# A change to a kernel

A Trainium2 kernel in raw Bass. Each change is traced through the code before it is run; then its result is given, and at the end why.

## The inputs

From the reference program:

~~~python
D_MODEL = 2048
BATCH = 1
SEQ = 512
DEPTH = 1
CHUNK = 64
N_MEM = 256
RMS_EPS = 1e-5
NEG_INF = -1e30
A_HEAD_DIM = 64
A_WIDTH = D_MODEL // 4
A_HEADS = A_WIDTH // A_HEAD_DIM
A_PREV_CHUNKS = 8
A_MAX_REL = 128
B_HEAD_DIM = 64
B_WIDTH = D_MODEL // 2
B_HEADS = B_WIDTH // B_HEAD_DIM
B_LORA_W = 64
B_LORA_A = 64
B_LORA_V = 32
B_LORA_G = 160
B_GN_EPS = 64e-5
C_HEAD_DIM = 64
C_WIDTH = D_MODEL // 4
C_HEADS = C_WIDTH // C_HEAD_DIM
C_KV_HEADS = 2
C_KV_WIDTH = C_KV_HEADS * C_HEAD_DIM
C_WINDOW = 128
C_PREV_CHUNKS = C_WINDOW // CHUNK - 1
T5_BUCKETS = 32
T5_MAX_DIST = 128
MIX_WIDTH = A_WIDTH + B_WIDTH + C_WIDTH
X_HEADS = 4
X_HEAD_DIM = 128
X_WIDTH = X_HEADS * X_HEAD_DIM
D_FF = 4 * D_MODEL
B_SHIFT_SIZES = (B_WIDTH, B_WIDTH, B_WIDTH, B_LORA_W, B_LORA_A, B_LORA_G)
B_SHIFT_WIDTH = sum(B_SHIFT_SIZES)
B_SHIFT_SPLITS = [int(i) for i in np.cumsum(B_SHIFT_SIZES)[:-1]]
B_OFF = 3 * A_WIDTH
C_OFF = B_OFF + B_SHIFT_WIDTH
~~~

The reference program's inputs, by name, type and shape:

~~~text
x: float32 [1, 512, 2048]
mem: float32 [1, 256, 2048]
norm_mix: float32 [1, 2048]
w_in: float32 [1, 2048, 5664]
w_vres_down: float32 [0, 2048, 32]
w_out: float32 [1, 2048, 2048]
a_rel_bias: float32 [1, 257, 8]
rwkv_mu: float32 [1, 3360]
rwkv_mu_vres: float32 [0, 32]
rwkv_w0: float32 [1, 1024]
rwkv_w_up: float32 [1, 64, 1024]
rwkv_a0: float32 [1, 1024]
rwkv_a_up: float32 [1, 64, 1024]
rwkv_v0: float32 [0, 1024]
rwkv_v_up: float32 [0, 32, 1024]
rwkv_g_up: float32 [1, 160, 1024]
rwkv_k_k: float32 [1, 1024]
rwkv_k_a: float32 [1, 1024]
rwkv_r_k: float32 [1, 16, 64]
rwkv_ln_w: float32 [1, 1024]
rwkv_ln_b: float32 [1, 1024]
c_sinks: float32 [1, 8]
t5_bias: float32 [32, 8]
norm_x: float32 [1, 2048]
norm_mem: float32 [1, 2048]
x_wq: float32 [1, 2048, 512]
x_wk: float32 [1, 2048, 512]
x_wv: float32 [1, 2048, 512]
x_wo: float32 [1, 512, 2048]
norm_mlp: float32 [1, 2048]
mlp_w1: float32 [1, 2048, 8192]
mlp_w2: float32 [1, 8192, 2048]
norm_final: float32 [2048]
~~~

## The kernel

This version passes the check below. Parts that the changes do not touch are left out, as marked.

~~~python
from contextlib import ExitStack
import numpy as np
import concourse.bass as bass
from concourse import mybir
F32 = mybir.dt.float32
F32R = mybir.dt.float32r
ALU = mybir.AluOpType
ACT = mybir.ActivationFunctionType
P = 128
SEQ, D, N_MEM, D_FF = 512, 2048, 256, 8192
TT = SEQ // P
KT = D // P
L = 64
NC = SEQ // L
PAIRS = 8
A_TILES = 12
C_TILES = 6
QKV = A_TILES + C_TILES
UNITS = 8
RAW = 4
LORA_W, PAIR_W, REST_W = 288, 384, 512
SPL_IN, SPL = 3, 2
SPLIT_W = max(SPL_IN * 2 * PAIR_W, SPL * 2 * REST_W)
G_C = 1
G_PAIR = G_C + C_TILES // 3
G_A = G_PAIR + PAIRS
G_IN = G_A + A_TILES // 3
# ... lines 28 to 41 left out
MU_R, MU_K, MU_V, W0, A0, K_K, K_A, R_K, N_PRM = range(9)
HALF_W0, HALF_A0, ONE_MINUS_KA = range(3)
LEVELS = [2, 4, 8, 16]
B = 32
def hybrid_layer(nc, x, x_turned, mem_turned, gains, w_lora, w_pairs, w_rest, w_down, pair_prm, fin_prm, gup_tail, lora_mu,
                 a_line, c_line, sinks, norm_final, out):
    top = ExitStack()
    with top:
        def alloc(stack):
            return lambda name, shape, dt=F32: stack.enter_context(nc.sbuf_tensor(name, shape, dt))
# ... lines 52 to 57 left out
        w_hi = sb("w_hi", [P, SPLIT_W], F32R)
        w_lo = sb("w_lo", [P, SPLIT_W], F32R)
# ... lines 60 to 67 left out
        scr_y = nc.dram_tensor("scr_y", (PAIRS, P, SEQ), F32).ap()
        scr_qkv = nc.dram_tensor("scr_qkv", (QKV // 3, 3, P, SEQ), F32).ap()
        lay1, lay2, lay3 = ExitStack(), ExitStack(), ExitStack()
        s1 = alloc(lay1)
        x_t = s1("x_t", [P, KT, SEQ])
        x_sq = s1("x_sq", [P, 4, SEQ])
        x_sum = s1("x_sum", [P, SEQ])
        lay1.close()
# ... lines 76 to 89 stand in the diff
        g_pad = s2("g_pad", [P, NC, L + 1])
        g_last = s2("g_last", [P, 2, NC])
        z_s, u_s = s2("z_s", [P, L]), s2("u_s", [P, L])
        st_s, st_g = s2("state", [P, 2, L]), s2("state_decayed", [P, L])
        prm, prm2 = s2("prm", [P, N_PRM + P]), s2("prm2", [P, 3])
        fprm, gup2 = s2("fprm", [P, 2 + P]), s2("gup2", [P, P])
# ... lines 96 to 102 stand in the diff
        s2("gap_b", [P, 5 * L])
        pad = [s2(f"pad{i}", [P, 1 + SEQ]) for i in range(3)]
        bonus_v = s2("bonus_v", [P, 3, SEQ])
        cen2 = s2("cen2", [P, L])
        bonv = [bonus_v[:, i, :] for i in range(3)]
        m128 = bonus_v[:, :, :].rearrange("p a b -> p (a b)")[:, 0:10 * P].rearrange("p (i n) -> p i n", n=P)
        lay2.close()
        s3 = alloc(lay3)
        h = s3("h", [P, TT, D])
        m_tmp = ExitStack()
        s5 = alloc(m_tmp)
# ... lines 114 to 141 left out
        x_tmp.close()
        s6 = alloc(lay3)
        xq_t = s6("xq_t", [P, 4, SEQ])
        xv_tok = s6("xv_tok", [P, 2, 512])
        x_zero = s6("x_zero", [P, N_MEM])
        x_s, x_p, x_pT = s6("x_s", [P, 2, N_MEM]), s6("x_p", [P, 4, N_MEM]), s6("x_pT", [P, 2, N_MEM])
        x_c = s6("x_c", [P, 4, 4])
        relu_t = s6("relu_t", [P, 2, SEQ])
        inv_row = diag[:, :, :].rearrange("p a b -> p (a b)")
        lay3.close()
        s = {n: sem(n) for n in """
# ... lines 153 to 163 stand in the diff
            f_done r_done raw_done s_ready mh_done ml_done
            t_ready op_hi op_split op_used op_evac squares_done last_done last_root
            out_ready out_scaled out_stored
            """.split()}
        xt_in = [sem(f"xt_in{u}") for u in range(UNITS)]
        w_landed = [sem(f"w_landed{i}") for i in range(RAW)]
        b_landed = [sem(f"b_landed{i}") for i in range(4)]
        def part(c):
            return slice(c * L, (c + 1) * L)
        HALF = (slice(0, L), slice(L, P))
# ... lines 174 to 182 left out
        def bank(b):
            return ps[:, b, :]
# ... lines 185 to 192 left out
        def col(buf, i):
            return buf[:, i:i + 1]
# ... lines 195 to 199 left out
        def rest_slot(buf, u):
            return buf[:, u % SPL * 2 * REST_W:(u % SPL + 1) * 2 * REST_W]
# ... lines 202 to 240 left out
            return buf[:, slot, :, :].rearrange("p k n -> p (k n)")
        def att_steps(v):
            if v < 4:
                return []
# ... lines 245 to 251 stand in the diff
            return (0, P) if i == 0 else (P * (i - 1), 2 * P)
        def unit_of(n):
            t, i = n // 4, n % 4
            return (("A", t, i) + a_window(i)) if t < 4 else (("C", t, i) + c_window(i))
# ... lines 256 to 339 left out
        def _(pool):
            steps = [0]
            def step(ins):
                steps[0] += 1
                ins.then_inc(s["pool_step"], 1)
                pool.wait_ge(s["pool_step"], steps[0])
# ... lines 346 to 351 left out
            pool.dma_start(prm[:, :], pair_prm[0]).then_inc(s["prm_in"], 16)
# ... lines 353 to 368 left out
            for i, b in enumerate(LEVELS):
                level(m128[:, 3 + i, :], b)
            for dst, src in ((mk_up, 0), (mk_upi, 1)):
                for hf in HALF:
                    step(nc.gpsimd.tensor_copy(dst[hf, :], m128[hf, src, hf]))
            for k in range(4):
                rows = block_rows(k)
                step(nc.gpsimd.tensor_copy(eye_b[rows, :], ident[rows, rows]))
                step(nc.gpsimd.tensor_copy(mk_1[rows, :], m128[rows, 2, rows]))
                for i in range(len(LEVELS)):
                    step(nc.gpsimd.tensor_copy(mk_lev[rows, i, :], m128[rows, 3 + i, rows]))
# ... lines 380 to 390 stand in the diff
                step(nc.gpsimd.memset(pad[i][:, 0:1], 0.0))
            step(nc.gpsimd.memset(g_pad[:, :, 0:1], 1.0))
            pool.sem_inc(s["consts"], 1)
            for g in range(G_C, G_IN):
                (q, elem), _, (f, fin) = stages(g)
# ... lines 396 to 401 stand in the diff
                    pool.wait_ge(s["fprm_in"], 32 * (f + 1))
                    step(nc.gpsimd.tensor_scalar(yc[:, :], yc[:, :], col(fprm, 0), col(fprm, 1), ALU.mult, ALU.add))
                    step(nc.gpsimd.tensor_tensor(yc[:, :], yc[:, :], bonv[f % 3][:, :], ALU.add))
                    pool.wait_ge(s["gate_ev"], f + 1)
                    nc.gpsimd.tensor_tensor(yc[:, :], yc[:, :], gs[:, :], ALU.mult).then_inc(s["y_fin"], 1)
                    pool.wait_ge(s["y_fin"], f + 1)
                    pool.dma_start(scr_y[f], yc[:, :]).then_inc(s["y_stored"], 16)
                    if f < PAIRS - 1:
# ... lines 410 to 418 stand in the diff
                b, _ = qkv_block(g)
                if b is not None and g < G_IN - 1:
                    pool.wait_ge(s["in_evac"], 3 * (g + 1))
                    for m in range(3):
                        pool.dma_start(scr_qkv[b, m], pad[m][:, 1:1 + SEQ]).then_inc(s["qkv_stored"], 16)
            pool.dma_start(sink[:, :], sinks.to_broadcast([P, 8])).then_inc(s["sink_in"], 16)
            for t in range(8):
# ... lines 426 to 430 left out
                for half in range(2):
# ... lines 432 to 452 left out
                    if n == 7:
                        pool.wait_ge(s["y_lo"], PAIRS)
# ... lines 455 to 465 left out
        def _(act):
            def copy(dst, src, scale=1.0):
                return nc.scalar.activation(dst, src, ACT.Copy, scale=scale)
            def hi(slot, landed, dst, used):
                act.wait_ge(w_landed[slot], 16 * landed)
                if used is not None:
                    act.wait_ge(s["w_used"], used)
                copy(dst, w_raw[:, slot, 0:dst.shape[-1]]).then_inc(s["w_hi_done"], 1)
# ... lines 474 to 479 left out
            def square_sum(t, j, src, junk):
                nc.scalar.activation(junk, src, ACT.Square, accum_out=ssq[:, t, j:j + 1])
                act.drain()
# ... lines 483 to 486 left out
            def load_tables(func):
                nc.scalar.activation(tiny[:, :], ident[:, 0:1], func)
                act.drain()
# ... lines 490 to 494 left out
            def gained_hi(kt, gidx, dst, src):
                copy(dst[:, kt, :], src[:, kt, :], scale=gain[:, gidx, kt:kt + 1]).then_inc(s["norm_hi"], 1)
# ... lines 497 to 500 left out
            def squared(j, kt, dst, src):
                if kt >= 4:
                    act.wait_ge(s["sum_ready"], KT * j + kt - 3)
                nc.scalar.activation(dst[:, kt % 4, :], src[:, kt, :], ACT.Square).then_inc(s["sq_ready"], 1)
# ... lines 505 to 507 left out
            def turned_hi(k, nb, gidx, tile):
                for kt in range(4 * nb, 4 * nb + 4):
                    act.wait_ge(s["tr_mm"], KT * (k - 2) + kt + 1)
                    copy(tile(kt), bank(turn_bank(k, kt)), scale=gain[:, gidx, kt:kt + 1]).then_inc(s["norm_hi"], 1)
# ... lines 512 to 519 left out
                x_hi(n)
                hi_in(n)
            mem_hi = mid_hi[:, :, :].rearrange("p a (b n) -> p (a b) n", n=N_MEM)
            def position(p, g):
                (q, elem), _, (f, fin) = stages(g)
# ... lines 525 to 530 stand in the diff
                if p == 0 and elem:
                    act.wait_ge(s["small_prm"], q + 1)
                    act.wait_ge(s["zw_mm"], q + 1)
                    nc.scalar.activation(sg[:, :], bank(4), ACT.Tanh, scale=0.5,
                                         bias=col(prm2, HALF_W0)).then_inc(s["zw_ev"], 1)
                    act.wait_ge(s["za_mm"], q + 1)
                    nc.scalar.activation(aa[:, :], bank(5), ACT.Tanh, scale=0.5,
# ... lines 538 to 549 stand in the diff
                    copy(v_tok[par][:, :], bank(3)).then_inc(s["vtok_ev"], 1)
                if p == 4 and elem:
                    act.wait_ge(s["cum_ready"], q + 1)
                    nc.scalar.activation(g_pad[:, :, 1:1 + L], chunks(cs), ACT.Exp, scale=-LOGW).then_inc(s["g_ready"], 1)
                    nc.scalar.activation(g_inv[:, :], cs[:, :], ACT.Exp, scale=LOGW).then_inc(s["g_ready"], 1)
                if p == 5 and fin:
                    act.wait_ge(s["gate_mm"], f + 1)
                    copy(gs[:, :], bank(5)).then_inc(s["gate_ev"], 1)
                if p == 6 and elem:
                    act.wait_ge(s["ss_max"], q + 1)
                    nc.scalar.activation(pad[1][:, 1:1 + SEQ], pad[1][:, 1:1 + SEQ], ACT.Sqrt).then_inc(s["ss_sqrt"], 1)
                if p == 7 and fin:
                    act.wait_ge(s["var_eps"], f + 1)
                    nc.scalar.activation(ysq[:, :], ysq[:, :], ACT.Sqrt).then_inc(s["var_sqrt"], 1)
                if p == 7 and elem:
                    load_tables(ACT.Exp)
                if p == 9 and elem:
                    act.wait_ge(s["ktok_mm"], q + 1)
                    copy(k_tok[par][:, :], bank(3)).then_inc(s["ktok_ev"], 1)
                if p == 13 and elem:
                    act.wait_ge(s["btok_mm"], q + 1)
                    copy(b_tok[par][:, :], bank(3)).then_inc(s["btok_ev"], 1)
                if p in (14, 16, 18, 20) and elem:
                    lv = (p - 14) // 2
                    act.wait_ge(s["xT_mm"], V_PER_PAIR * q + lv + 1)
                    copy(inv_b[:, :], ps[:, 5, NC * B:]).then_inc(s["xT_ev"], 1)
            for g in range(G_IN):
                _, (c, chain), (f, fin) = stages(g)
                if fin:
                    act.wait_ge(s["y_mm"], f + 1)
                    if f:
                        act.wait_ge(s["y_stored"], 16 * f)
                    copy(yc[:, :], bank(7)).then_inc(s["y_ev"], 1)
                for u in range(UNITS):
# ... lines 584 to 593 left out
                    if g == 1 and u == 0:
                        act.wait_ge(s["lora_shift"], 1)
                        nc.scalar.activation(lora[0:L, 0, :], lora[0:L, 0, :], ACT.Tanh).then_inc(s["lora_act"], 1)
                        nc.scalar.activation(lora[:, 1:3, :], lora[:, 1:3, :], ACT.Tanh, scale=0.5).then_inc(s["lora_act"], 1)
                    if chain:
                        act.wait_ge(s["z_mm"], NC * c + u + 1)
                        copy(z_s[:, :], ps[:, 6, 0:L]).then_inc(s["z_ev"], 1)
                    position(3 * u, g)
                    if chain:
                        act.wait_ge(s["u_mm"], NC * c + u + 1)
# ... lines 604 to 610 stand in the diff
                if n:
                    act.wait_ge(s["o_mm"], n)
                copy(att_pT[:, half, 0:keys], ps[:, 6, 0:keys]).then_inc(s["pT_ev"], 1)
            def att_exp(n, half):
                kind, t, i, key0, keys = unit_of(n)
# ... lines 616 to 622 left out
            def att_step(st):
# ... lines 624 to 629 left out
                if n >= 0 and n % 4 == 3:
                    t = n // 4
                    act.wait_ge(s["o_mm"], n + 1)
                    copy(act_hi[:, t if t < 4 else t + 8, :], bank(7)).then_inc(s["o_hi"], 1)
            act.wait_ge(s["sink_in"], 16)
            for g in range(G_XK, G_XQ):
                for u in range(UNITS):
# ... lines 637 to 643 left out
                    if 4 <= v < 4 + PAIRS:
                        act.wait_ge(s["y_landed"], 16 * PAIRS)
# ... lines 646 to 666 left out
            for st in range(16 + 3):
                n = st
                if n < 16:
# ... lines 670 to 672 left out
                    nc.scalar.activation(x_p[:, n % 4, :], x_s[:, n % 2, :], ACT.Exp, bias=x_c[:, n % 4, 1:2],
                                         scale=rq[:, 0, n % 4:n % 4 + 1],
# ... lines 675 to 770 left out
        def _(dve):
            V = nc.vector
            def lo(n, slot, dst, high):
                dve.wait_ge(s["w_hi_done"], n + 1)
                V.tensor_tensor(dst, w_raw[:, slot, 0:dst.shape[-1]], high.bitcast(F32),
                                ALU.subtract).then_inc(s["w_split"], 1)
# ... lines 777 to 807 left out
            def gained_lo(k, kt, gidx, dst_hi, dst_lo, src):
                dve.wait_ge(s["norm_hi"], KT * k + kt + 1)
                V.scalar_tensor_tensor(dst_lo[:, kt, :], src[:, kt, :], gain[:, gidx, kt:kt + 1],
                                       dst_hi[:, kt, :].bitcast(F32), ALU.mult, ALU.subtract).then_inc(s["norm_lo"], 1)
# ... lines 812 to 815 left out
            def turned_lo(k, nb, gidx, tile_hi, tile_lo):
                for kt in range(4 * nb, 4 * nb + 4):
                    dve.wait_ge(s["norm_hi"], KT * k + kt + 1)
                    V.scalar_tensor_tensor(tile_lo(kt), bank(turn_bank(k, kt)), gain[:, gidx, kt:kt + 1],
                                           tile_hi(kt).bitcast(F32), ALU.mult, ALU.subtract).then_inc(s["norm_lo"], 1)
# ... lines 821 to 829 left out
            T1, T2 = pad[0][:, 1:1 + SEQ], pad[1][:, 1:1 + SEQ]
            ka_col, rk_col, kk_col = col(prm, K_A), col(prm, R_K), col(prm, K_K)
            def masked(dst, b, m):
                return V.tensor_tensor(chunks(dst), ps[:, b, :].rearrange("p (c t) -> p c t", c=NC),
                                       over_chunks(m), ALU.mult)
            mem_hi = mid_hi[:, :, :].rearrange("p a (b n) -> p (a b) n", n=N_MEM)
            mem_lo = mid_lo[:, :, :].rearrange("p a (b n) -> p (a b) n", n=N_MEM)
            def position(p, g):
                (q, elem), _, (f, fin) = stages(g)
# ... lines 839 to 844 stand in the diff
                if p == 0 and elem:
                    dve.wait_ge(s["prm_in"], 16 * (q + 1))
                    V.tensor_scalar(prm2[:, 0:2], prm[:, W0:W0 + 2], 0.5, None, ALU.mult)
                    V.tensor_scalar(prm2[:, 2:3], ka_col, -1.0, 1.0, ALU.mult, ALU.add).then_inc(s["small_prm"], 1)
                    dve.wait_ge(s["in_evac"], 3 * (q + G_PAIR + 1))
                    for dst, src in zip((rr, kk_, vv), pad):
                        V.tensor_tensor(dst[:, :], src[:, 0:SEQ], src[:, 1:1 + SEQ], ALU.subtract)
                if p == 1 and elem:
                    dve.drain()
                    for i, (dst, src) in enumerate(zip((rr, kk_, vv), pad)):
                        last = V.scalar_tensor_tensor(dst[:, :], dst[:, :], col(prm, MU_R + i), src[:, 1:1 + SEQ],
                                                      ALU.mult, ALU.add)
                    last.then_inc(s["shifted"], 1)
                if p == 2 and elem:
                    dve.wait_ge(s["zw_ev"], q + 1)
                    V.tensor_scalar(sg[:, :], sg[:, :], 0.5, 0.5, ALU.mult, ALU.add)
                    dve.wait_ge(s["za_ev"], q + 1)
                    V.tensor_scalar(aa[:, :], aa[:, :], 0.5, 0.5, ALU.mult, ALU.add)
                if p == 3 and elem:
# ... lines 864 to 869 stand in the diff
                if p == 5 and fin:
                    dve.wait_ge(s["var_mm"], f + 1)
                    V.tensor_scalar(ysq[:, :], bank(3), GN_EPS, None, ALU.add).then_inc(s["var_eps"], 1)
                if p == 5 and elem:
                    dve.drain()
# ... lines 875 to 886 stand in the diff
                if p == 8 and elem:
                    V.reciprocal(T2[:, SEQ // 2:], T2[:, SEQ // 2:])
                    dve.drain()
                    V.scalar_tensor_tensor(kkn[:, :], kk_[:, :], kk_col, T2, ALU.mult, ALU.mult)
                if p == 8 and elem:
                    dve.drain()
                    V.scalar_tensor_tensor(chunks(aT[par]), chunks(kkn), -1.0, g_pad[:, :, 0:L],
                                           ALU.mult, ALU.mult).then_inc(s["ab_ready"], 1)
                if p == 9 and elem:
                    V.tensor_tensor(aa[:, :], aa[:, :], kkn[:, :], ALU.mult)
                if p == 10 and elem:
                    dve.drain()
                    V.tensor_tensor(aa[:, :], aa[:, :], g_inv[:, :], ALU.mult).then_inc(s["bt_ready"], 1)
                if p == 10 and elem:
                    dve.wait_ge(s["bon_mm"], q + 1)
                    if q >= 3:
                        dve.wait_ge(s["y_fin"], q - 2)
                    V.tensor_tensor(bonv[q % 3][:, :], bank(5), vv[:, :], ALU.mult).then_inc(s["bon_ev"], 1)
                if p == 11 and elem:
                    dve.wait_ge(s["mak_mm"], q + 1)
                    masked(makT[par], 4, mk_up[:, :]).then_inc(s["mak_ev"], 1)
                    dve.wait_ge(s["mrk_mm"], q + 1)
                    masked(mrkT[par], 5, mk_upi[:, :]).then_inc(s["mrk_ev"], 1)
# ... lines 910 to 916 stand in the diff
                    dve.drain()
                    V.tensor_tensor(packed_chunks(inv[:, :]), packed_chunks(inv[:, :]), over_chunks(eye_b[:, :]),
                                    ALU.add).then_inc(s["inv_init"], 1)
                if p == 13 and fin:
                    dve.wait_ge(s["var_sqrt"], f + 1)
                    V.reciprocal(ysq[:, :], ysq[:, :]).then_inc(s["rstd_ready"], 1)
                if p >= 14 and p % 2 == 0 and elem:
                    lv = (p - 14) // 2
                    dve.wait_ge(s["t_mm"], T_PER_PAIR * q + lv + 1)
                    if lv < len(LEVELS):
                        V.tensor_tensor(packed_chunks(t_lev[:, :]), packed_chunks(ps[:, 4, 0:NC * B]),
                                        over_chunks(mk_lev[:, lv, :]), ALU.mult).then_inc(s["t_ev"], 1)
                    else:
                        V.tensor_copy(t_lev[:, :], ps[:, 4, 0:NC * B]).then_inc(s["t_ev"], 1)
                        dve.wait_ge(s["xT_mm"], V_PER_PAIR * q + lv + 1)
                        masked(invT[par], 3, mk_upi[:, :]).then_inc(s["xT_ev"], 1)
                    if lv == 0:
                        dve.wait_ge(s["mrb_mm"], q + 1)
                        masked(mrbT[par], 3, mk_upi[:, :]).then_inc(s["mrb_ev"], 1)
                if p >= 15 and p % 2 == 1 and elem:
                    lv = (p - 15) // 2
                    if lv < len(LEVELS):
                        dve.wait_ge(s["x_mm"], X_PER_PAIR * q + lv + 1)
                        V.tensor_tensor(inv[:, :], inv[:, :], ps[:, 5, 0:NC * B], ALU.add).then_inc(s["x_ev"], 1)
# ... lines 941 to 946 left out
            def evacuate(g, m):
# ... lines 948 to 951 left out
                if m == 0:
# ... lines 953 to 958 left out
                    else:
                        dve.wait_ge(s["bon_ev"], g - G_PAIR)
# ... lines 961 to 964 left out
            for g in range(G_IN):
                _, (c, chain), _ = stages(g)
                for u in range(UNITS):
# ... lines 968 to 978 left out
                    if g == 1 and u == 0:
# ... lines 980 to 986 left out
                        dve.drain()
# ... lines 988 to 995 left out
                    if chain and u:
                        dve.drain()
                        V.tensor_scalar(st_g[:, :], st_s[:, u % 2, :], g_last[:, c % 2, u:u + 1], None, ALU.mult)
                    for third in range(3):
                        if chain and third == 2 and u < NC - 1:
                            dve.wait_ge(s["s_mm"], (NC - 1) * c + u + 1)
                            dst, gl = st_s[:, (u + 1) % 2, :], g_last[:, c % 2, u:u + 1]
                            if u == 0:
                                V.tensor_scalar(dst, ps[:, 6, 2 * L:3 * L], gl, None, ALU.mult).then_inc(s["s_ev"], 1)
                            else:
                                dve.drain()
# ... lines 1007 to 1015 stand in the diff
                if kind == "C":
                    V.tensor_tensor(att_c[:, j, 2:3], att_c[:, j, 2:3], att_c[:, j, 3:4], ALU.add)
                    dve.drain()
                V.reciprocal(att_c[:, j, 0:1], att_c[:, j, 2:3])
                dve.drain()
# ... lines 1021 to 1046 left out
            def att_out_lo(st):
                n = st - 1
                if n >= 0 and n % 4 == 3:
# ... lines 1050 to 1052 left out
                    V.tensor_tensor(act_lo[:, mt, :], bank(7), act_hi[:, mt, :].bitcast(F32),
                                    ALU.subtract).then_inc(s["o_lo"], 1)
# ... lines 1055 to 1113 left out
            for st in range(16 + 3):
                n = st
                if n < 16:
# ... lines 1117 to 1119 left out
                    V.tensor_tensor_reduce(out=x_s[:, n % 2, :], in0=ps[:, n % 2, 0:N_MEM], in1=x_zero[:, :],
                                           scale=1.0, scalar=-3e38, op0=ALU.add, op1=ALU.max,
# ... lines 1122 to 1143 left out
            def up_lo(c, u):
                lo(UNITS * (G_MLP + c) + u, u % RAW, rest_slot(w_lo, u), rest_slot(w_hi, u))
# ... lines 1146 to 1176 left out
            def op_add(c, n):
# ... lines 1178 to 1181 left out
                for t in range(2):
                    dst = h[:, 2 * i + t, cols]
                    V.tensor_tensor(dst, dst, bank(2 * SET_OF[n] + t), ALU.add).then_inc(s["op_evac"], 1)
# ... lines 1185 to 1192 left out
            def sum_low(c, a, high, sums_read):
                dve.wait_ge(s["mh_done"], 7 * c + high)
# ... lines 1195 to 1198 left out
                V.tensor_tensor(quarter(*low_of(a)), quarter(sums, a), quarter(sum_hi, a).bitcast(F32),
                                ALU.subtract).then_inc(s["ml_done"], 1)
            def mlp_body(c, last=False):
                op_lo(c - 1, 0)
                sum_low(c - 1, A11, 1, 0)
                token_sums(c - 1)
# ... lines 1205 to 1222 stand in the diff
                            last_weight_sum(c - 1, 1)
                    if pair == 5:
                        rectified(c, 0)
                        rectified(c, 1)
                    up_lo(c + (pair + 4) // UNITS, (pair + 4) % UNITS)
# ... lines 1228 to 1236 left out
            for u in range(UNITS):
# ... lines 1238 to 1245 left out
                if u == 5:
                    dve.wait_ge(s["row_mm"], 3)
                    V.tensor_copy(inv_row, bank(0)).then_inc(s["op_evac"], 2)
# ... lines 1249 to 1289 left out
        def _(pe):
            mm = nc.tensor.matmul
# ... lines 1292 to 1317 left out
            def diagonal_grams(b, lhsT, rhs):
                for c in range(NC):
                    for k in (0, 2, 1, 3):
                        hf, cols = HALF[k // 2], block_cols(c, k)
                        last = mm(ps[block_rows(k), b, packed(c)], lhsT[hf, cols], rhs[hf, cols], start=True, stop=True)
                return last
# ... lines 1324 to 1343 left out
            def corner_t(b):
                for c in range(NC):
                    for k in (0, 2):
                        last = mm(ps[block_rows(k + 1), b, packed(c)], m_abT[block_rows(k), block_cols(c, k + 1)],
                                  inv[block_rows(k), packed(c)], start=True, stop=True)
                return last
            def corner_x(b, whole):
                for c in range(NC):
                    for k in (0, 2):
                        rows, cols = block_rows(k + 1), block_cols(c, k + 1)
# ... lines 1354 to 1360 stand in the diff
                if g == 0 and p == 21:
                    row_of_sums(0, x_sum[:, :], 3, SEQ)
                if p == 0 and elem:
                    pe.wait_ge(s["prm_in"], 16 * (q + 1))
# ... lines 1365 to 1368 left out
                    mm(bank(4), prm[0:L, N_PRM:], lora[0:L, 0, :], start=True, stop=True).then_inc(s["zw_mm"], 1)
                    mm(bank(5), prm[L:P, N_PRM:], lora[L:P, 0, :], start=True, stop=True).then_inc(s["za_mm"], 1)
                if p == 3 and elem:
                    pe.wait_ge(s["shifted"], q + 1)
                    if q:
# ... lines 1374 to 1390 stand in the diff
                if p == 8 and elem:
                    pe.wait_ge(s["bon_in"], q + 1)
# ... lines 1393 to 1399 stand in the diff
                    if fin:
                        pe.wait_ge(s["var_eps"], f + 1)
                    to_tokens(3, kk_dec).then_inc(s["ktok_mm"], 1)
                if p == 10 and elem:
                    pe.wait_ge(s["ab_ready"], q + 1)
                    pe.wait_ge(s["ss_max"], q + 1)
                    grams(4, kk_dec, aT[par]).then_inc(s["mak_mm"], 1)
                if p == 11 and elem:
                    pe.wait_ge(s["bon_ev"], q + 1)
                    grams(5, kk_dec, rT[par]).then_inc(s["mrk_mm"], 1)
# ... lines 1410 to 1416 stand in the diff
                    pe.wait_ge(s["ktok_ev"], q + 1)
                    to_tokens(3, aa).then_inc(s["btok_mm"], 1)
                if p >= 14 and p % 2 == 0 and elem:
                    lv = (p - 14) // 2
                    if lv == 0:
                        pe.wait_ge(s["btok_ev"], q + 1)
                        grams(3, aa, rT[par]).then_inc(s["mrb_mm"], 1)
                        pe.wait_ge(s["inv_init"], q + 1)
# ... lines 1425 to 1430 left out
                    else:
                        corner_t(4).then_inc(s["t_mm"], 1)
                        pe.wait_ge(s["mrb_ev"], q + 1)
                        inv_turned(lambda c, k: ps[block_rows(k), 3, block_cols(c, k)]).then_inc(s["xT_mm"], 1)
                if p >= 15 and p % 2 == 1 and elem:
# ... lines 1436 to 1440 left out
                    else:
                        corner_x(3, invT[par]).then_inc(s["xT_mm"], 1)
            def chain_z(c, u):
                par = c % 2
                dst = ps[:, 6, 0:L]
                if u:
                    pe.wait_ge(s["s_ev"], (NC - 1) * c + u)
# ... lines 1448 to 1450 left out
                last.then_inc(s["z_mm"], 1)
            def chain_u(c, u):
                par = c % 2
                if u == 0:
                    pe.wait_ge(s["xT_ev"], V_PER_PAIR * (c + 1))
                pe.wait_ge(s["z_ev"], NC * c + u + 1)
                both(ps[:, 6, L:2 * L], invT[par][:, part(u)], z_s, True, True).then_inc(s["u_mm"], 1)
            def chain_sy(c, u):
                par = c % 2
# ... lines 1460 to 1698 left out
            def down_op(c, n):
# ... lines 1700 to 1704 left out
                low, slot = low_of(a)
# ... lines 1706 to 1721 left out
            def whole_product(u, t, k):
                kt, i, tp = 2 * (u % 2) + k, t // 2, slice(t % 2 * P, (t % 2 + 1) * P)
                a = kt // 2 + 2 * i
                low, slot = low_of(a)
# ... lines 1726 to 1757 left out
def kernel(x, mem, norm_mix, w_in, w_vres_down, w_out, a_rel_bias, rwkv_mu, rwkv_mu_vres, rwkv_w0, rwkv_w_up, rwkv_a0,
# ... lines 1759 to 1800 left out
    prm = np.stack([v.reshape(PAIRS, P) for v in vecs], axis=2)
    wa_up = np.concatenate([arr(rwkv_w_up)[0], arr(rwkv_a_up)[0]], axis=0).reshape(P, PAIRS, P).transpose(1, 0, 2)
    g_up = arr(rwkv_g_up)[0].reshape(160, PAIRS, P).transpose(1, 0, 2)
    fin = np.stack([arr(rwkv_ln_w)[0].reshape(PAIRS, P), arr(rwkv_ln_b)[0].reshape(PAIRS, P)], axis=2)
# ... lines 1805 to 1827 left out
~~~

## The check

Each version is built for the chip and then run in the instruction-level simulator with its race detector on. The run must end, and the outputs must be finite and agree with the reference within bounds. A version can fail by a data race, a semaphore race, a deadlock, NaN or inf, wrong values, a read of memory that it has not written, or a refusal by the build. The simulator fills memory that was never written with NaN and refuses most reads of bytes that still belong to an earlier tile.

## Change 1, to the kernel above

~~~diff
--- before.py
+++ after.py
@@ -76,14 +76,21 @@
         s2 = alloc(lay2)
         rr, kk_, vv = s2("r_s", [P, SEQ]), s2("k_s", [P, SEQ]), s2("v_s", [P, SEQ])
         sg, aa, cs = s2("sig_w", [P, SEQ]), s2("a_gate", [P, SEQ]), s2("cum_sig", [P, SEQ])
-        g_inv = s2("g_inv", [P, SEQ])
-        kkn, kp, kk_dec = s2("kk_norm", [P, SEQ]), s2("k_mod", [P, SEQ]), s2("k_dec", [P, SEQ])
+        var_tmp = ExitStack()
+        s_var = alloc(var_tmp)
+        y2_hi, y2_lo = (s_var(n, [P, SEQ], F32R) for n in ("y_sq_hi", "y_sq_lo"))
+        var_tmp.close()
+        kkn, kk_dec = s2("kk_norm", [P, SEQ]), s2("k_dec", [P, SEQ])
+        g_inv, kp = s2("g_inv", [P, SEQ]), s2("k_mod", [P, SEQ])
         m_abT = s2("m_abT", [P, SEQ])
         inv, inv_b, t_lev = (s2(n, [P, NC * B]) for n in ("inv", "inv_turned", "t_level"))
-        s2("gap_a", [P, 3 * NC * B])
-        spare, yc, ysq, gs = s2("spare", [P, SEQ]), s2("y_cent", [P, SEQ]), s2("y_sq", [P, SEQ]), s2("gate", [P, SEQ])
+        sq_hi, sq_lo = s2("sq_hi", [P, SEQ], F32R), s2("sq_lo", [P, SEQ], F32R)
+        s2("gap_a", [P, NC * B])
+        r_first, ysq, gs = s2("r_dec0", [P, SEQ]), s2("y_sq", [P, SEQ]), s2("gate", [P, SEQ])
         two = lambda name: [s2(f"{name}{i}", [P, SEQ]) for i in range(2)]
-        rT, aT, b_tok, k_tok, v_tok = two("r_dec"), two("a_dec"), two("b_tok"), two("k_tok"), two("v_tok")
+        yc, r_second = s2("y_cent", [P, SEQ]), s2("r_dec1", [P, SEQ])
+        rT = [r_first, r_second]
+        aT, b_tok, k_tok, v_tok = two("a_dec"), two("b_tok"), two("k_tok"), two("v_tok")
         makT, mrbT = two("makT"), two("mrbT")
         rms_row, ones = s2("rms_row", [P, SEQ]), s2("ones", [P, P])
         mrkT, invT = two("mrkT"), two("invT")
@@ -96,7 +103,7 @@
         lora = s2("lora", [P, 3, SEQ])
         lmu = s2("lora_mu", [P, 3])
         rm = s2("restart", [P, SEQ])
-        eye2, ones2, mean2 = s2("eye2", [P, L]), s2("ones2", [P, P]), s2("mean2", [P, P])
+        eye2, ones2, mean2 = s2("eye2", [P, L]), s2("ones2", [P, P], F32R), s2("mean2", [P, P], F32R)
         mk_up, mk_upi = s2("mk_up", [P, L]), s2("mk_upi", [P, L])
         mk_1, eye_b = s2("mk_1", [P, B]), s2("eye_b", [P, B])
         mk_lev = s2("mk_lev", [P, len(LEVELS), B])
@@ -153,11 +160,11 @@
             rq_ready sq_ready sum_ready row_mm row_mean row_root row_ready in_done memt_in gain_in prm_in fprm_in lmu_in consts ones_set zeroed pool_step
             ssq_act ms_ready rms_sqrt tr_mm norm_hi norm_lo
             w_hi_done w_split w_used in_evac lora_shift lora_act
-            small_prm shifted zw_mm za_mm zw_ev za_ev sq_k ss_mm ss_max ss_sqrt cum_ready g_ready bon_in bon_mm bon_ev
+            small_prm shifted zw_mm za_mm zw_ev za_ev sq_k sq_split ss_mm ss_max ss_sqrt cum_ready g_ready bon_in bon_mm bon_ev
             vtok_mm vtok_ev ktok_mm ktok_ev btok_mm btok_ev ab_ready kt_ready bt_ready
-            mak_mm mak_ev mrk_mm mrk_ev mrb_mm mrb_ev mab_mm mabT_mm inv_init
+            mak_mm mak_ev mrk_mm mrk_ev mrb_mm mrb_ev mabT_mm inv_init
             t_mm t_ev x_mm x_ev xT_mm xT_ev
-            z_mm z_ev u_mm u_ev s_mm s_ev y_mm y_ev ysq_ready var_mm var_eps var_sqrt rstd_ready gate_mm gate_ev y_fin y_stored
+            z_mm z_ev u_mm u_ev s_mm s_ev y_mm y_ev ysq_ready var_split var_mm var_eps var_sqrt rstd_ready gate_mm gate_ev y_fin y_stored
             qkv_stored v_in y_landed y_hi y_lo vt_mm vt_ev qk_in bias_in bias_ready sink_in
             sc_mm sc_max sc_neg p_exp p_ready seam pT_mm pT_ev o_mm o_hi o_lo
             h_in gout_in bank_evac xs_mm xs_max xs_neg xp_exp xp_ready xpT_mm xpT_ev xo_mm xo_hi xo_lo xvt_mm xvt_ev
@@ -245,7 +252,7 @@
             steps_ = [v - 4] if v < 23 else [2 * v - 27, 2 * v - 26] if v < 28 else [v + 1]
             return [st for st in steps_ if st <= ATT_PAIRS]
         def mem_tiles(p, g):
-            return range(2 * (p - 13), 2 * (p - 12)) if g == G_IN - 1 and 13 <= p < 21 else ()
+            return range(2 * (p - 9), 2 * (p - 8)) if g == G_IN - 1 and 9 <= p < 17 else ()
         def a_window(i):
             return 0, P * (i + 1)
         def c_window(i):
@@ -380,11 +387,11 @@
             for hf in HALF:
                 step(nc.gpsimd.tensor_copy(eye2[hf, :], ident[hf, hf]))
             step(nc.gpsimd.tensor_scalar(cen2[:, :], eye2[:, :], -1.0 / L, None, ALU.add))
-            step(nc.gpsimd.memset(ones2[:, :], 0.0))
-            step(nc.gpsimd.memset(mean2[:, :], 0.0))
-            for hf in HALF:
-                step(nc.gpsimd.memset(ones2[hf, hf], 1.0))
-                step(nc.gpsimd.memset(mean2[hf, hf], 1.0 / L))
+            for i, dst, value in ((7, ones2, 1.0), (8, mean2, 1.0 / L)):
+                step(nc.gpsimd.memset(m128[:, i, :], 0.0))
+                for hf in HALF:
+                    step(nc.gpsimd.memset(m128[hf, i, hf], value))
+                step(nc.gpsimd.tensor_copy(dst[:, :], m128[:, i, :]))
             step(nc.gpsimd.memset(rm[:, :], 1.0))
             step(nc.gpsimd.memset(chunks(rm)[:, :, 0:1], 0.0))
             for i in range(3):
@@ -396,6 +403,10 @@
                 if elem and q < PAIRS - 1:
                     pool.wait_ge(s["bon_ev"], q + 1)
                     pool.dma_start(prm[:, :], pair_prm[q + 1]).then_inc(s["prm_in"], 16)
+                if g == G_IN - 2:
+                    pool.wait_ge(s["y_mm"], PAIRS)
+                    pool.dma_start(h[:, 2:4, :].rearrange("p t (u n) -> p (t u) n", n=2 * N_MEM),
+                                   mem_turned.rearrange("u p n -> p u n")).then_inc(s["memt_in"], 16)
                 if fin:
                     pool.wait_ge(s["rstd_ready"], f + 1)
                     step(nc.gpsimd.tensor_tensor(yc[:, :], yc[:, :], ysq[:, :], ALU.mult))
@@ -410,9 +421,6 @@
                         pool.dma_start(fprm[:, :], fin_prm[f + 1]).then_inc(s["fprm_in"], 16)
                         pool.dma_start(gup2[96:P, :], gup_tail[f + 1]).then_inc(s["fprm_in"], 16)
                 if g == G_IN - 1:
-                    pool.wait_ge(s["y_stored"], 16 * PAIRS)
-                    pool.dma_start(h[:, 2:4, :].rearrange("p t (u n) -> p (t u) n", n=2 * N_MEM),
-                                   mem_turned.rearrange("u p n -> p u n")).then_inc(s["memt_in"], 16)
                     pool.wait_ge(s["qkv_stored"], 48 * (QKV // 3 - 1))
                     for i, t in enumerate((8, A_TILES + 5)):
                         pool.dma_start(att_pT[:, i, :], scr_qkv[t // 3, t % 3]).then_inc(s["v_in"], 16)
@@ -525,6 +533,7 @@
                 par = q % 2
                 if g == G_IN - 1 and p == 8:
                     act.wait_ge(s["memt_in"], 16)
+                    act.wait_ge(s["y_stored"], 16 * PAIRS)
                 for kt in mem_tiles(p, g):
                     squared(1, kt, mem_sq, mem_t)
                     gained_hi(kt, 2, mem_hi, mem_t)
@@ -538,12 +547,14 @@
                                          bias=col(prm2, HALF_A0)).then_inc(s["za_ev"], 1)
                 if p == 2 and elem:
                     act.wait_ge(s["shifted"], q + 1)
+                    nc.scalar.activation(sq_hi[:, :], kk_[:, :], ACT.Square, scale=col(prm, K_K))
                     nc.scalar.activation(pad[0][:, 1:1 + SEQ], kk_[:, :], ACT.Square,
                                          scale=col(prm, K_K)).then_inc(s["sq_k"], 1)
                 if p == 3 and fin:
                     if f:
                         act.wait_ge(s["y_fin"], f)
                     act.wait_ge(s["y_ev"], f + 1)
+                    nc.scalar.activation(y2_hi[:, :], yc[:, :], ACT.Square)
                     nc.scalar.activation(ysq[:, :], yc[:, :], ACT.Square).then_inc(s["ysq_ready"], 1)
                 if p == 3 and elem:
                     act.wait_ge(s["vtok_mm"], q + 1)
@@ -604,7 +615,7 @@
                         copy(u_s[:, :], ps[:, 6, L:2 * L]).then_inc(s["u_ev"], 1)
                     position(3 * u + 1, g)
                     position(3 * u + 2, g)
-            hi(0, UNITS * G_IN // RAW + 1, rest_slot(w_hi, 0), UNITS * G_IN)
+            hi(0, UNITS * G_IN // RAW + 1, rest_slot(w_hi, 0), UNITS * G_IN - 1)
             def att_turned(n, half):
                 keys = unit_of(n)[4]
                 act.wait_ge(s["pT_mm"], 2 * n + half + 1)
@@ -839,6 +850,7 @@
                 par = q % 2
                 if g == G_IN - 1 and p == 8:
                     dve.wait_ge(s["memt_in"], 16)
+                    dve.wait_ge(s["y_stored"], 16 * PAIRS)
                 for kt in mem_tiles(p, g):
                     summed(1, kt, mem_sum, mem_sq)
                     gained_lo(1, kt, 2, mem_hi, mem_lo, mem_t)
@@ -864,6 +876,12 @@
                     dve.drain()
                     V.tensor_tensor_scan(cs[:, :], rm[:, :], sg[:, :], 0.0, ALU.mult, ALU.add).then_inc(s["cum_ready"], 1)
                     V.tensor_scalar(kp[:, :], aa[:, :], ka_col, prm2[:, 2:3], ALU.mult, ALU.add)
+                    dve.wait_ge(s["sq_k"], q + 1)
+                    V.tensor_tensor(sq_lo[:, :], T1, sq_hi[:, :].bitcast(F32), ALU.subtract).then_inc(s["sq_split"], 1)
+                if p == 4 and fin:
+                    dve.wait_ge(s["ysq_ready"], f + 1)
+                    V.tensor_tensor(y2_lo[:, :], ysq[:, :], y2_hi[:, :].bitcast(F32),
+                                    ALU.subtract).then_inc(s["var_split"], 1)
                 if p == 5 and elem:
                     dve.wait_ge(s["ss_mm"], q + 1)
                     V.tensor_scalar(T2, bank(4), 1e-24, None, ALU.max).then_inc(s["ss_max"], 1)
@@ -875,12 +893,15 @@
                     V.tensor_tensor(kp[:, :], kp[:, :], kk_[:, :], ALU.mult)
                 if p == 6 and elem:
                     dve.drain()
-                    V.scalar_tensor_tensor(T1, rr[:, :], rk_col, kp[:, :], ALU.mult, ALU.mult).then_inc(s["bon_in"], 1)
+                    V.scalar_tensor_tensor(sq_hi[:, :], rr[:, :], rk_col, kp[:, :], ALU.mult, ALU.mult)
+                    V.scalar_tensor_tensor(T1, rr[:, :], rk_col, kp[:, :], ALU.mult, ALU.mult)
                 if p == 6 and elem:
                     dve.wait_ge(s["g_ready"], 2 * (q + 1))
                     V.tensor_tensor(kk_dec[:, :], kp[:, :], g_inv[:, :], ALU.mult).then_inc(s["kt_ready"], 1)
                     V.tensor_tensor(chunks(rT[par]), chunks(rr), g_pad[:, :, 1:1 + L], ALU.mult)
                     V.tensor_copy(g_last[:, par, :], g_pad[:, :, L:L + 1].rearrange("p c o -> p (c o)"))
+                    dve.drain()
+                    V.tensor_tensor(sq_lo[:, :], T1, sq_hi[:, :].bitcast(F32), ALU.subtract).then_inc(s["bon_in"], 1)
                 if p == 7 and elem:
                     dve.wait_ge(s["ss_sqrt"], q + 1)
                     V.reciprocal(T2[:, 0:SEQ // 2], T2[:, 0:SEQ // 2])
@@ -910,7 +931,6 @@
                 if p == 12 and elem:
                     dve.wait_ge(s["mabT_mm"], q + 1)
                     masked(m_abT, 5, mk_up[:, :])
-                    dve.wait_ge(s["mab_mm"], q + 1)
                     V.tensor_tensor(packed_chunks(inv[:, :]), packed_chunks(ps[:, 4, 0:NC * B]), over_chunks(mk_1[:, :]),
                                     ALU.mult)
                 if p == 13 and elem:
@@ -1007,9 +1027,10 @@
                                 V.scalar_tensor_tensor(dst, ps[:, 6, 2 * L:3 * L], gl, st_g[:, :],
                                                        ALU.mult, ALU.add).then_inc(s["s_ev"], 1)
                         position(3 * u + third, g)
+                        if g == G_IN - 1 and u == UNITS - 1 and third == 0:
+                            lo(UNITS * G_IN, 0, rest_slot(w_lo, 0), rest_slot(w_hi, 0))
                         if g and u == UNITS - 1:
                             evacuate(g, third)
-            lo(UNITS * G_IN, 0, rest_slot(w_lo, 0), rest_slot(w_hi, 0))
             def att_divide(n, half):
                 kind, keys, j = unit_of(n)[0], unit_of(n)[4], slot_of(n, half)
                 dve.wait_ge(s["p_exp"], 2 * n + half + 1)
@@ -1205,18 +1226,19 @@
                 op_lo(c - 1, 1)
                 first_weight_sums(c - 1, 0)
                 sum_low(c - 1, A12, 2, 4)
+                up_lo(c, 2)
                 sum_low(c - 1, S2, 4, 4)
                 sum_low(c - 1, S1, 5, 2)
                 last_weight_sum(c - 1, 0)
                 sum_low(c - 1, A21, 6, 3)
                 sum_low(c - 1, S4, 7, 4)
                 sum_low(c - 1, A22, 3, 1)
-                up_lo(c, 2)
-                up_lo(c, 3)
                 for pair in range(6):
                     for n in (2 * pair, 2 * pair + 1):
                         op_add(c - 1, n)
                         op_lo(c - 1, n + 2)
+                        if n == 1:
+                            up_lo(c, 3)
                         if n == 5:
                             first_weight_sums(c - 1, 1)
                         if n == 6:
@@ -1354,7 +1376,9 @@
                         last = mm(ps[block_rows(k), b, cols], t_lev[rows, packed(c)], whole[rows, cols],
                                   start=True, stop=True)
                 return last
-            T1 = pad[0][:, 1:1 + SEQ]
+            def sums_of_split(b, weights, high, low):
+                mm(bank(b), weights[:, :], high[:, :], start=True, stop=False)
+                return mm(bank(b), weights[:, :], low[:, :], start=False, stop=True)
             def position(p, g):
                 (q, elem), _, (f, fin) = stages(g)
                 par = q % 2
@@ -1374,17 +1398,17 @@
                         pe.wait_ge(s["xT_ev"], V_PER_PAIR * q)
                     to_tokens(3, vv, cen2).then_inc(s["vtok_mm"], 1)
                 if p == 4 and elem:
-                    pe.wait_ge(s["sq_k"], q + 1)
+                    pe.wait_ge(s["sq_split"], q + 1)
                     pe.wait_ge(s["zw_ev"], q + 1)
-                    mm(bank(4), ones2[:, :], T1, start=True, stop=True).then_inc(s["ss_mm"], 1)
+                    sums_of_split(4, ones2, sq_hi, sq_lo).then_inc(s["ss_mm"], 1)
                 if p == 5 and fin:
-                    pe.wait_ge(s["ysq_ready"], f + 1)
+                    pe.wait_ge(s["var_split"], f + 1)
                     if elem:
                         pe.wait_ge(s["vtok_ev"], q + 1)
                         pe.wait_ge(s["za_ev"], q + 1)
                     else:
                         pe.wait_ge(s["xT_ev"], V_PER_PAIR * PAIRS)
-                    mm(bank(3), mean2[:, :], ysq[:, :], start=True, stop=True).then_inc(s["var_mm"], 1)
+                    sums_of_split(3, mean2, y2_hi, y2_lo).then_inc(s["var_mm"], 1)
                     pe.wait_ge(s["fprm_in"], 32 * (f + 1))
                     mm(bank(5), fprm[:, 2:2 + P], lora[:, 1, :], start=True, stop=False)
                     mm(bank(5), gup2[96:P, :], lora[96:P, 2, :], start=False, stop=True).then_inc(s["gate_mm"], 1)
@@ -1393,7 +1417,7 @@
                     if fin:
                         pe.wait_ge(s["gate_ev"], f + 1)
                     pe.wait_ge(s["za_ev"], q + 1)
-                    mm(bank(5), ones2[:, :], T1, start=True, stop=True).then_inc(s["bon_mm"], 1)
+                    sums_of_split(5, ones2, sq_hi, sq_lo).then_inc(s["bon_mm"], 1)
                 if p == 9 and elem:
                     pe.wait_ge(s["kt_ready"], q + 1)
                     pe.wait_ge(s["vtok_ev"], q + 1)
@@ -1410,7 +1434,7 @@
                 if p == 12 and elem:
                     pe.wait_ge(s["bt_ready"], q + 1)
                     pe.wait_ge(s["mak_ev"], q + 1)
-                    diagonal_grams(4, aT[par], aa).then_inc(s["mab_mm"], 1)
+                    diagonal_grams(4, aT[par], aa)
                     pe.wait_ge(s["mrk_ev"], q + 1)
                     grams(5, aa, aT[par]).then_inc(s["mabT_mm"], 1)
                 if p == 13 and elem:
~~~

### Trace

1. Hunks in order.
- Layout: `y_sq_hi`/`y_sq_lo` (F32R) share bytes with `kkn`/`kk_dec`; `g_inv`, `kp` move; `sq_hi`, `sq_lo` are new; `spare` goes; `rT[0]` and `yc` swap regions.
- `ones2`, `mean2` become F32R. Semaphores `sq_split`, `var_split` are added and `mab_mm` removed.
- `mem_tiles` moves from p 13..20 to p 9..16.
- Pool: `ones2`/`mean2` are built in `m128` slots 7, 8 and copied. The `mem_turned` load moves to g == G_IN-2 behind `y_mm`, and the `y_stored` wait leaves Pool.
- ACT: `y_stored` wait at p 8; extra Square writes into `sq_hi` and `y2_hi`; the last `hi` waits `UNITS * G_IN - 1`.
- DVE: `y_stored` wait at p 8; subtractions into `sq_lo`, `y2_lo`; `bon_in` moves; the `mab_mm` wait goes; the last `lo` moves to u 7, third 0; `up_lo(c, 2)` and `up_lo(c, 3)` move.
- PE: split sums into banks 4, 3, 5; `diagonal_grams` no longer increments.

2. Layout in bytes per partition from the lay2 base. Each [P, SEQ] is 2048 and each [P, NC*B] is 1024. `rr, kk_, vv, sg, aa, cs` end at 12288. `kkn` is 12288..14336 and `kk_dec` ends at 16384, with y2_hi and y2_lo on exactly those two. Then `g_inv` to 18432, `kp` 20480, `m_abT` 22528, three small tiles 25600, `sq_hi` 27648, `sq_lo` 29696, gap 30720, `rT[0]` 32768, `ysq` 34816, `gs` 36864, `yc` 38912, `rT[1]` 40960. Before the change the same point was 36864 plus two `r_dec` tiles, 40960. Later tiles keep their addresses and the total does not grow.

3. Does the early memory load hit live data? `h[:, 2:4, :]` covers 16384..32768: `g_inv` through `rT[0]`. G_IN = 1+2+8+4 = 15. The wait `in_evac, 3 * (q + G_PAIR + 1)` at p 0 suggests that pair q runs its elementwise stage at g = q+4, so q 7 at g 11, chain 7 at g 12, fin 7 at g 13 = G_IN-2. Fin 7 touches `yc`, `ysq`, `gs`, y2_hi, y2_lo, `bonv`, `fprm`, `gup2`, `lora` and `mean2`; the ones placed in step 2 are all outside the range. `y_mm` at 8 follows `chain_u`, which waits `xT_ev, V_PER_PAIR * (c + 1)`, and that follows DVE's last inverse work on `inv`, `t_lev`, `m_abT`. Pair 7 uses `rT[1]`; pair 6's reads of `rT[0]` are earlier PE matmuls, and the Trainium skill's TensorE page has matmuls completing in program order. The load is closed by `pool.wait_ge(s["y_mm"], PAIRS)`.
Can Pool stall there? y_mm 8 needs chain 7, which does not need fin 7 from Pool. No cycle.

4. The removed `y_stored` wait. Memory tiles written in g 14 may lie on `yc`, whose store may still be reading. ACT and DVE both take `y_stored, 16 * PAIRS` at p 8, before the first tile at p 9. The Pool DMA into `att_pT` now follows only `qkv_stored`. If `att_pT` lay on 36864..38912, it would write the bytes that the `scr_y[7]` store reads. Its allocation is left out, and so is the wait before the reload of `scr_y`. No printed line shows an overlap; this stays open as a risk.

5. `y2_hi` over `kkn`. ACT writes it at p 3 fin. DVE's last read of `kkn` was p 9 of the previous g, and ACT at p 13 of that g waited `btok_mm`, behind PE's `bt_ready`, incremented by DVE at p 10. Closed. `y2_lo` over `kk_dec`: PE's last reader is `grams(5, kk_dec, rT[par])`, and DVE waited `mrk_mm` at p 11 of the previous g. In the other direction, PE reads both at p 5; DVE waits `var_mm` at p 5 before it writes `kk_dec` at p 6 and `kkn` at p 8. Next trip, ACT passed `var_eps` at p 7 before rewriting y2_hi. Closed.

6. `sq_hi`, `sq_lo`, T1 for q 0. ACT p 2 writes `sq_hi`, then `pad[0]`, and increments `sq_k` to 1. DVE p 3 waits 1, writes `sq_lo`, `sq_split` 1. PE p 4 sums into bank 4, `ss_mm` 1. DVE p 5 waits it, so its p 6 rewrite of `sq_hi` follows PE's read. After the two products DVE has `dve.drain()` before `sq_lo` reads them, which the Trainium skill's VectorE warning on same-engine reads makes worth checking; the drain stands between. `bon_in` follows, PE p 8 reads, and DVE p 10 waits `bon_mm`. For q 1, ACT at p 2 waits `shifted` 2, which DVE gives after that p 10. For q 7 the numbers are 8 in the same shape.

7. Does the later `bon_in` or the new DVE wait on `sq_k` make a cycle? DVE p 3 needs ACT p 2, which needs only `shifted` from DVE p 1 and earlier ACT waits. `bon_in` now comes after DVE's wait for `g_ready`, given by ACT at p 4 from `cum_ready`. DVE p 4 waits `ysq_ready`, behind `y_fin` f from the earlier fin. PE p 5 waits `var_split` from DVE p 4. All point backwards.

8. Values. 1.0 and 1/64 are powers of two, exact in F32R. High and low parts are summed into one bank with start on the first and stop on the second, both F32R with F32R weights. The split keeps most of fp32 precision. Weights are written by Pool `tensor_copy` into F32R tiles, after zeroing and two half fills in `m128` 7 and 8. `m128` has ten slots; slots 3 to 6 are level masks already copied out, and each step waits on `pool_step`. `bonus_v` is overwritten only later, behind its own pairs.

9. `mab_mm` removal. DVE reads banks 5 and 4 after `mabT_mm`, carried by the matmuls after `diagonal_grams`. PE completes in order, so bank 4 has landed too. PE's next work at p 13 is bank 3. Closed.

10. The final `hi`, n = 120. `rest_slot` 0 covers columns 0..1024. The input phase has three slots of 768; if numbered by n % 3, columns 0..1536 belong to units 117 and 118, and unit 119 has 1536..2304. `w_used` 119 says 118 is finished. The slot function is left out, but the constant agrees exactly with that reading. DVE's `lo` waits `w_hi_done` 121 at u 7; ACT's remaining positions 21..23 of g 14 have no memory tile (they end at p 16), so no printed line there waits on a later DVE step.

11. MLP order. `up_lo(c, 2)` comes earlier and needs ACT's high for unit 2; `up_lo(c, 3)` comes after op 1 but before unit 4 at the end of pair 0, so `w_split` order 2, 3, 4 holds. ACT's and PE's order is left out. One way to a cycle would be ACT placing unit 2 behind a sum that waits on DVE's later sums; no printed line shows it.

12. Weighing. The riskiest new access is the early load over `g_inv`..`rT[0]`, closed by `y_mm` at PAIRS and the exact 16384..32768 boundary. The byte layout lines up and the replacement waits sit ahead of the moved work. Left open are `att_pT` against the `yc` store and the moved `up_lo` (a deadlock), both resting on unseen lines. The forecast is a pass.

Verdict before the run: it passes the check (chance of passing: 77 in 100).

### Result

The version passed the check. It also gave the right result on a Trainium2 chip.

## Why change 1 passed

A near version failed with a data race:

~~~text
RaceCondition: Single-core race (core 0)
WRITE(y_sq_hi) without proper synchronization with prior op WRITE(h) that updates memt_in to 16, but this WRITE only waited on memt_in >= 0. The prior op is SDMA packets on SWDGE queue 0 (qPoolDynamic) engines 0,1,2,3,4,5,6,7,8,9,10,11,12,13,14,15 (#44 on engine 0).
Prior Instruction I-1788 :  PL DMACopy wait:S[y_mm]>=8 out=[dt.float32@h_set+4096:[[8192, 128], [512, 8], [1, 512]]] in=[dt.float32@in_mem_turned_set:[[512, 128], [65536, 8], [1, 512]]] queue=qPoolDynamic mode=Copy oob_is_err=True cce_op=AluOpType.bypass single_packet=False ant_dge_precooked=False  update:S[memt_in]+=16
[cut]
~~~

From that version to this one:

~~~diff
--- before.py
+++ after.py
@@ -77,9 +77,10 @@
         rr, kk_, vv = s2("r_s", [P, SEQ]), s2("k_s", [P, SEQ]), s2("v_s", [P, SEQ])
         sg, aa, cs = s2("sig_w", [P, SEQ]), s2("a_gate", [P, SEQ]), s2("cum_sig", [P, SEQ])
-        g_inv = s2("g_inv", [P, SEQ])
-        kkn, kp, kk_dec = s2("kk_norm", [P, SEQ]), s2("k_mod", [P, SEQ]), s2("k_dec", [P, SEQ])
         var_tmp = ExitStack()
-        y2_hi, y2_lo = (alloc(var_tmp)(n, [P, SEQ], F32R) for n in ("y_sq_hi", "y_sq_lo"))
+        s_var = alloc(var_tmp)
+        y2_hi, y2_lo = (s_var(n, [P, SEQ], F32R) for n in ("y_sq_hi", "y_sq_lo"))
         var_tmp.close()
+        kkn, kk_dec = s2("kk_norm", [P, SEQ]), s2("k_dec", [P, SEQ])
+        g_inv, kp = s2("g_inv", [P, SEQ]), s2("k_mod", [P, SEQ])
         m_abT = s2("m_abT", [P, SEQ])
         inv, inv_b, t_lev = (s2(n, [P, NC * B]) for n in ("inv", "inv_turned", "t_level"))
~~~

The weakest place is the early `mem_turned` load at `g == G_IN - 2`. Pool gates it with `pool.wait_ge(s["y_mm"], PAIRS)`, and the last fin stage is still ahead. The load fills `h[:, 2:4, :]`, bytes 16384..32768 of the shared region (the message's `h_set+4096` floats, 8 × 512 floats long). Nothing that fin 7 still touches may lie there. Here `y2_hi, y2_lo` are allocated right after `cs`, at 12288..16384, under `kkn` and `kk_dec`. They end exactly where the load begins, and `ysq`, `gs` and `yc` take 32768..38912, from the load's end on.

In the near version `g_inv`, `kkn`, `kp` and `kk_dec` came first, so `y_sq_hi` sat at 20480..22528, on `m_abT`, and `y_sq_lo` on 22528..24576. ACT's `nc.scalar.activation(y2_hi[:, :], yc[:, :], ACT.Square)` for pair 7 then had no wait on `memt_in` (`only waited on memt_in >= 0`). The message names both the DMA, with `S[y_mm]>=8`, and the write of `y_sq_hi`.

The rule, from the message and the code: bytes handed to a DMA may be written again by a compute engine only after something that shows its completion to that engine, such as a wait on its semaphore. The DMA page likewise says that only the full increment shows that the data landed. The near version on a chip: not run.

The trace in hindsight. Step 3 decided it: it checked fin 7's buffers, y2_hi and y2_lo included, against 16384..32768, using step 2's byte layout, which recounts correctly. Step 4 is false in "now follows only `qkv_stored`": Pool's queue has by then also passed `y_mm` 8 and, in fin 7, `y_fin` 8; it does not wait on `y_stored` for the last `scr_y` store. The pass settles for the simulator both open doubts, `att_pT` against that store and a deadlock through the moved `up_lo`. Step 3's stage numbers, step 10's three-slot reading and step 11 rested on left-out lines; step 8's claim about F32R precision was a guess.

To carry over. When a DMA into a reused region is issued earlier, lay out in bytes every buffer that the remaining stages still read or write, new scratch tiles included, and check that each lies outside the destination.
